# A change to a kernel

A Trainium2 kernel in Tile. Each change is traced through the code before it is run; then its result is given, and at the end why.

## The inputs

From the reference program:

~~~python
D_MODEL = 2048
BATCH = 1
SEQ = 256
DEPTH = 1
DEC_BATCH = 8
DEC_SEQ = 1
PAST_LEN = 2048
PAGE_SIZE = 128
BRANCH_W = D_MODEL // 2
N_BRANCH = 3
R_HEAD = 64
R_HEADS = BRANCH_W // R_HEAD
R_LORA_W = 64
R_LORA_A = 64
R_LORA_G = 64
R_GN_EPS = 64e-5
R_COLS = 3 * BRANCH_W + R_LORA_W + R_LORA_A + R_LORA_G
R_SPLITS = [BRANCH_W, 2 * BRANCH_W, 3 * BRANCH_W, 3 * BRANCH_W + R_LORA_W, 3 * BRANCH_W + R_LORA_W + R_LORA_A]
M_HEADS = 4
M_DK = BRANCH_W // M_HEADS
M_DV = BRANCH_W // M_HEADS
CONV_W = 4
M_COLS = 4 * BRANCH_W + 2 * M_HEADS
M_SPLITS = [2 * BRANCH_W, 3 * BRANCH_W, 3 * BRANCH_W + M_HEADS, 3 * BRANCH_W + 2 * M_HEADS]
G_HEADS = 4
G_DK = BRANCH_W // (2 * G_HEADS)
G_DV = BRANCH_W // G_HEADS
G_LR = 16
G_GATE_NORM = 16.0
G_COLS = 2 * G_HEADS * G_DK + 2 * BRANCH_W + G_LR
G_SPLITS = [G_HEADS * G_DK, 2 * G_HEADS * G_DK, 2 * G_HEADS * G_DK + BRANCH_W, 2 * G_HEADS * G_DK + BRANCH_W + G_LR]
GATE_COLS = N_BRANCH * D_MODEL
CHUNK = 64
EPS = 1e-6
~~~

The reference program's inputs, by name, type and shape:

~~~text
x_prompt: float32 [1, 256, 2048]
x_sample: float32 [8, 1, 2048]
state_rwkv_shift: float32 [1, 8, 3264]
state_rwkv_wkv: float32 [1, 8, 16, 64, 64]
state_mlstm_conv: float32 [1, 8, 3, 2048]
state_mlstm_C: float32 [1, 8, 4, 256, 256]
state_mlstm_n: float32 [1, 8, 4, 256]
state_mlstm_m: float32 [1, 8, 4]
state_gla_S: float32 [1, 8, 4, 128, 256]
norm1_g: float32 [1, 2048]
w_in: float32 [1, 2048, 16600]
gate_b: float32 [1, 3, 2048]
rwkv_mu: float32 [1, 3264]
rwkv_w0: float32 [1, 1024]
rwkv_w2: float32 [1, 64, 1024]
rwkv_a0: float32 [1, 1024]
rwkv_a2: float32 [1, 64, 1024]
rwkv_g2: float32 [1, 64, 1024]
rwkv_k_k: float32 [1, 1024]
rwkv_k_a: float32 [1, 1024]
rwkv_r_k: float32 [1, 16, 64]
rwkv_ln_g: float32 [1, 1024]
rwkv_ln_b: float32 [1, 1024]
mlstm_conv_w: float32 [1, 4, 2048]
mlstm_conv_b: float32 [1, 2048]
mlstm_i_b: float32 [1, 4]
mlstm_f_b: float32 [1, 4]
mlstm_norm_g: float32 [1, 1024]
gla_a2: float32 [1, 16, 512]
gla_a_b: float32 [1, 512]
gla_norm_g: float32 [1, 1024]
w_branch: float32 [1, 3, 1024, 2048]
w_out: float32 [1, 2048, 2048]
norm2_g: float32 [1, 2048]
ffn_w_gu: float32 [1, 2048, 11264]
ffn_w_down: float32 [1, 5632, 2048]
final_norm_g: float32 [2048]
~~~

## The kernel

This version passes the check below. Parts that the changes do not touch are left out, as marked.

~~~python
from contextlib import ExitStack
import numpy as np
import concourse.bass as bass
from concourse import mybir
F32 = mybir.dt.float32
F32R = mybir.dt.float32r
U8 = mybir.dt.uint8
AF = mybir.ActivationFunctionType
ALU = mybir.AluOpType
AX = mybir.AxisListType
PSUM = bass.MemoryType.PSUM
DRAM = bass.MemoryType.DRAM
P = 128
T = 256
B = 8
N = T + B
D = 2048
KD = D // P
BW = 1024
D_FF = 5632
EXP_HALF = float(np.exp(-0.5))
INV = 28
WARM = 2
LAST = 4
R0, M0, G0, GT0 = 0, 3264, 7368, 10456
LV = [1, 2, 4, 8, 16, 32, 64]
VEC = {}
NV = 0
for _n, _w in (("n1", 16), ("n2", 16), ("nf", 16), ("gb", 48), ("mu", 26), ("w0", 8), ("a0", 8), ("kk", 8),
               ("ka", 8), ("rk", 8), ("lg", 8), ("lb", 8), ("cw", 64), ("cb", 16), ("mn", 8), ("gab", 4),
               ("gn", 8), ("ib", 1), ("fb", 1), ("e6", 1), ("e64", 1)):
    VEC[_n] = NV
    NV += _w
CST = {}
NC = 0
# ... lines 36 to 38 left out
def _groups():
    two = [(0, 4), (4, 4), (8, 4), (12, 4)]
    def win(name, c0):
        g.append((name, "w_in", [(c0, 256)], two))
    def gates(n):
        for _ in range(n):
            j, c = todo.pop(0)
            win(("gate", j, c), GT0 + D * j + 256 * c)
    g = [("S", "w_in", None, [(0, 2), (2, 2)] + two[1:])]
    todo = [(j, c) for j in range(3) for c in range(8)]
    gla = []
    for q in range(2):
        gla += [(("g", i, q), G0 + 512 * i + 256 * q) for i in range(2)]
        for h in (2 * q, 2 * q + 1):
            gla += [(("g", 2, h), G0 + 1024 + 256 * h), (("g", 3, h), G0 + 2064 + 256 * h)]
    for q in range(4):
        for i in range(3):
            win(("r", i, q), R0 + i * BW + 256 * q)
        gates(1)
        for i, off in enumerate((0, 1024, 2048, 3080)):
            win(("m", i, q), M0 + off + 256 * q)
            if i % 2:
                gates(1)
    for i, (name, c0) in enumerate(gla):
        win(name, c0)
        if i % 3 == 2:
            gates(1)
    gates(len(todo))
    for c in range(8):
        for j in range(3):
            g.append((("br", j, c), ("w_branch", j), [(256 * c, 256)], [(0, 4), (4, 4)]))
    for c in range(8):
        g.append((("out", c), "w_out", [(256 * c, 256)], two))
    for hf in range(2):
        for f in range(22):
            ff = 22 * hf + f
            g.append((("gu", ff), "ffn_w_gu", [(128 * ff, 128), (D_FF + 128 * ff, 128)], two))
        for c in range(8):
            g.append((("down", hf, c), "ffn_w_down", [(256 * c, 256)],
                      [(22 * hf + k, n) for k, n in ((0, 4), (4, 4), (8, 4), (12, 4), (16, 3), (19, 3))]))
    return g
def _feat(v):
    v = np.asarray(v)
    v = v.reshape(v.shape[:-1] + (-1, P))
    return np.ascontiguousarray(np.moveaxis(np.moveaxis(v, -1, 0), -1, 1))
def _pad_r(v):
    out = np.zeros(v.shape[:-1] + (26 * P,), np.float32)
    out[..., :3264] = v
    return out
# ... lines 88 to 98 left out
    for _, mat, cols, units in groups:
# ... lines 100 to 113 left out
    def put(n, v):
        v = v.reshape(P, -1)
        vecs[:, VEC[n]:VEC[n] + v.shape[1]] = v
# ... lines 117 to 132 left out
    def cput(n, v):
        cst[:v.shape[0], CST[n]:CST[n] + v.shape[1]] = v
    same = (r[:, None] // 64 == r[None, :] // 64).astype(f32)
# ... lines 136 to 168 left out
def _rows(s):
    b, h, k, _ = s.shape
    return np.ascontiguousarray(s.reshape(b, h, k, 2, P).transpose(1, 4, 0, 3, 2))
def _cols(s):
    h, _, b, _, k = s.shape
    return s.transpose(2, 0, 4, 3, 1).reshape(b, h, k, 256)
OUTS = {
# ... lines 176 to 190 left out
def _unfeat(v):
    return np.ascontiguousarray(v.transpose(2, 1, 0).reshape(v.shape[2], -1))
# ... lines 193 to 196 left out
    cs = r["o_cs"].transpose(3, 2, 1, 0).reshape(B, 2, 2048)
    sw = r["o_swkv"].reshape(2, 8, B, 64, 64).transpose(2, 1, 0, 3, 4).reshape(B, 16, 64, 64)
    pw = r["o_pwkv"].reshape(2, 64, 8, 64).transpose(2, 0, 3, 1).reshape(1, 1, 16, 64, 64)
# ... lines 200 to 207 left out
def body(tc, a, stop=None):
    nc = tc.nc
    act, vec, pe, pool = nc.scalar, nc.vector, nc.tensor, nc.gpsimd
    ctx = ExitStack()
    def sb(name, bufs=1, **kw):
        return tc.tile_pool(name=name, bufs=bufs, **kw)
    def tt(out, x, y, op):
        vec.tensor_tensor(out=out, in0=x, in1=y, op=op)
    def stt(out, x, s, y, op0, op1):
        vec.scalar_tensor_tensor(out=out, in0=x, scalar=s, in1=y, op0=op0, op1=op1)
    def af(out, x, f, bias=0.0, scale=1.0):
        act.activation(out=out, in_=x, func=f, bias=bias, scale=scale)
    def mm(out, lhsT, rhs, start=True, stop=True):
        pe.matmul(out, lhsT=lhsT, rhs=rhs, start=start, stop=stop)
    MUL, ADD, SUB, MAX, MIN = ALU.mult, ALU.add, ALU.subtract, ALU.max, ALU.min
    with ctx:
        const = ctx.enter_context(sb("const"))
# ... lines 225 to 229 left out
        def mx():
            return psx.tile([P, 512], F32, tag="mx", name="mx")
        xh = xp.tile([P, KD, N], F32R, tag="xh", name="xh")
        xl = xp.tile([P, KD, N], F32R, tag="xl", name="xl")
        vecs = const.tile([P, NV], F32, name="vecs")
        nvec = const.tile([P, 72], F32, name="nvec")
        cst = const.tile([P, NC], F32, name="cst")
        gm = const.tile([P, len(LV), P], U8, name="gm")
        ga = const.tile([P, 512], F32, name="ga")
        rsB = const.tile([P, N], F32, name="rsB")
        shT = const.tile([P, 26, B], F32, name="shT")
        cvT = const.tile([P, 16, 3, B], F32, name="cvT")
        nT = const.tile([P, 8, B], F32, name="nT")
        mT = const.tile([4, B], F32, name="mT")
        muS = const.tile([P, 26, B], F32, name="muS")
        omm = const.tile([P, 26], F32, name="omm")
        cvS = const.tile([P, 16, B], F32, name="cvS")
        sh_o = const.tile([P, 26, 9], F32, name="sh_o")
        cv_o = const.tile([P, 16, 11], F32, name="cv_o")
        def V(n, i=0, w=1):
            return vecs[:, VEC[n] + i:VEC[n] + i + w]
        def NVv(n, i=0, w=1):
            o = {"gb": 0, "w0": 48, "a0": 56, "ka": 64}[n] + i
            return nvec[:, o:o + w]
        def C(n, w=128):
            return cst[:, CST[n]:CST[n] + w]
        ident, bones, cen, ones = C("id"), C("bones"), C("cen"), C("ones")
        onesR = const.tile([P, P], F32R, name="onesR")
        bonesR = const.tile([P, P], F32R, name="bonesR")
        cenR = const.tile([P, P], F32R, name="cenR")
        groups = _groups()
        where = {}
        off = 0
        for name, _, _, units in groups:
# ... lines 264 to 266 left out
        def weights(name, k0, nk, soon):
            raw = wp.tile([P, 4, 256], F32, tag="raw", name="raw", bufs=3)
            wh = wp.tile([P, 4, 256], F32R, tag="wh", name="wh", bufs=3)
            wl = wp.tile([P, 4, 256], F32R, tag="wl", name="wl", bufs=3)
            o = where[name, k0]
            with tc.high_priority() if soon else ExitStack():
                nc.sync.dma_start(
                    out=raw[:, 0:nk, :],
                    in_=a["wst"][o:o + nk * P * 256].rearrange("(p k c) -> p k c", p=P, k=nk))
                act.copy(out=wh[:, 0:nk, :], in_=raw[:, 0:nk, :])
                tt(wl[:, 0:nk, :], raw[:, 0:nk, :], wh[:, 0:nk, :].bitcast(F32), SUB)
            return wh, wl
        gi = {g[0]: g for g in groups}
        def unit(name, ps, k0, nk, hi, lo, kof=0, soon=True):
            units = gi[name][3]
            wh, wl = weights(name, k0, nk, soon)
            for c in range(2):
                cs = slice(128 * c, 128 * c + 128)
                for k in range(nk):
                    kk = k0 + k - kof
                    first = k0 == units[0][0] and k == 0
                    last = k0 == units[-1][0] and k == nk - 1
                    o = ps[c][:, 0:N]
                    mm(o, wh[:, k, cs], hi[:, kk, :], first, False)
                    mm(o, wh[:, k, cs], lo[:, kk, :], False, False)
                    mm(o, wl[:, k, cs], hi[:, kk, :], False, last)
                fill()
        def pair():
            return [psw.tile([P, 512], F32, tag="ps", name="ps") for _ in range(2)]
        def project(name, hi, lo, kof=0):
            ps = pair()
            for k0, nk in gi[name][3]:
                unit(name, ps, k0, nk, hi, lo, kof)
            return ps
        mix, bg, tick, stores, every = {}, [], [0], [], [2]
        def store(out, in_):
            stores.append((out, in_))
        def fill():
            now, stores[:] = stores[:], []
            for o, i in now:
                nc.sync.dma_start(out=o, in_=i)
            for lane in list(mix):
                while mix[lane] and next(mix[lane][0], 0) == 0:
                    mix[lane].pop(0)
                if not mix[lane]:
                    del mix[lane]
            tick[0] += 1
            if tick[0] % every[0] == 0:
                step(1)
        def step(n):
            while n and bg:
                g = bg.pop(0)
                if next(g, 0) is None:
                    bg.append(g)
                    n -= 1
        def both(*gens):
            gens = list(gens)
            while gens:
                gens = [g for g in gens if next(g, 0) is None]
                yield
        def table(last):
            dep = mybir.DependencyInfo(mybir.DependencyClass.NoSync, mybir.DependencyReason.DATA)
            pl = act.preload_act_table_set("natural_log_exp_and_others")
            tc.add_manual_dep(pl.ins, last.ins.name, dep, reason="table set")
        def scaled(dst, ps):
            with tc.high_priority():
                for s in range(2):
                    tt(dst[:, s, :], ps[s][:, 0:N], rsB, MUL)
        def csplit(src, hl):
            hi, lo = hl
            act.copy(out=hi, in_=src)
            tt(lo, src, hi.bitcast(F32), SUB)
            return hl
        def csum(o, w, hl):
            mm(o, w, hl[0], True, False)
            mm(o, w, hl[1], False, True)
        def split(hi, lo, src):
            act.copy(out=hi, in_=src)
            tt(lo, src, hi.bitcast(F32), SUB)
        o_d = [dr.tile([P, 8, N], F32, name=f"o_d{j}") for j in range(3)]
        g_d = dr.tile([P, 48, N], F32, name="g_d")
        rq_d = dr.tile([B, BW], F32, name="rq_d")
        rk_d = dr.tile([B, BW], F32, name="rk_d")
        rg_d = dr.tile([B, 4, 3, P], F32, name="rg_d")
        nd = [dr.tile([4 * 16640 + 64], F32, name=f"nd{q}") for q in range(4)]
        xd = [[dr.tile([4 * 16640 + 64], F32, name=f"xd{q}{i}") for i in range(2)] for q in range(4)]
        def flat(t, o, ap):
            return bass.AP(tensor=t.tensor, offset=t.offset + o, ap=ap)
# ... lines 355 to 359 left out
        ip = ictx.enter_context(sb("in", side="right"))
        def first(k0, nk):
            t = ip.tile([P, 4, N], F32, tag="xs", name="xs", bufs=5)
            nc.sync.dma_start(out=t[:, 0:nk, :], in_=a["xT"][:, k0:k0 + nk, :])
            for k in range(nk):
                af(xh[:, k0 + k, :], t[:, k, :], AF.Identity, scale=V("n1", k0 + k))
                stt(xl[:, k0 + k, :], t[:, k, :], V("n1", k0 + k), xh[:, k0 + k, :].bitcast(F32), MUL, SUB)
            pool.tensor_tensor(out=t[:, 0:nk, :], in0=t[:, 0:nk, :], in1=t[:, 0:nk, :], op=MUL)
            while nk > 1:
                nk //= 2
                pool.tensor_tensor(out=t[:, 0:nk, :], in0=t[:, 0:nk, :], in1=t[:, nk:2 * nk, :], op=ADD)
            sqs.append(t)
        sqs = []
        nc.scalar.dma_start(out=vecs, in_=a["vecs"])
        nc.scalar.dma_start(out=cst, in_=a["cst"])
        nc.scalar.dma_start(out=shT, in_=a["shT"])
        psS, psR = pair(), pair()
        wu = ip.tile([P, 512], F32, name="wu")
        pool.memset(wu, 0.0)
        for _ in range(WARM):
            mm(psS[0], wu[:, 0:128], wu)
        for k0, nk in gi["S"][3]:
            first(k0, nk)
            unit("S", psS, k0, nk, xh, xl, soon=False)
            if k0 + nk == 16:
                ps = mx()
                for i, t in enumerate(sqs):
                    mm(ps[:, 0:N], ones, t[:, 0, :], i == 0, i == len(sqs) - 1)
            if k0 + nk in (4, 8, 12, 16):
                unit(("r", 0, 0), psR, k0 + nk - 4, 4, xh, xl, soon=False)
        af(rsB, ps[:, 0:N], AF.Ln, bias=V("e6"), scale=1.0 / D)
        af(rsB, rsB, AF.Exp, scale=-0.5)
        vec.tensor_scalar(out=omm, in0=V("mu", 0, 26), scalar1=-1.0, scalar2=1.0, op0=MUL, op1=ADD)
        tt(muS, shT, V("mu", 0, 26).unsqueeze(2).to_broadcast([P, 26, B]), MUL)
        LW = [rp.tile([P, BW], F32R, name=f"LW{i}") for i in range(3)]
        LX = [rp.tile([P, 2, N], F32R, name=f"LX{i}") for i in range(3)]
        H0, H1 = slice(0, 64), slice(64, 128)
        def setup():
            lw = ip.tile([P, BW], F32, tag="xs", name="lw", bufs=5)
            lgw = ip.tile([64, BW], F32, tag="xs", name="lgw", bufs=5)
            gf = ip.tile([P, len(LV), P], F32, tag="xs", name="gf", bufs=5)
            for t, n in ((lw, "lw"), (lgw, "lgw"), (cvT, "cvT"), (nT, "nT"), (mT, "mT"), (ga, "ga"), (gf, "gm")):
                nc.sync.dma_start(out=t, in_=a[n])
            for n, w in (("gb", 48), ("w0", 8), ("a0", 8), ("ka", 8)):
                vec.tensor_scalar(out=NVv(n, 0, w), in0=V(n, 0, w), scalar1=-1.0, scalar2=None, op0=MUL)
            for i, src, hh, hl in ((0, lw[H0], H0, H1), (1, lw[H1], H1, H0), (2, lgw, H0, H1)):
                act.copy(out=LW[i][hh], in_=src)
                tt(LW[i][hl], src, LW[i][hh].bitcast(F32), SUB)
            for t, n in ((onesR, ones), (bonesR, bones), (cenR, cen)):
                act.copy(out=t, in_=n)
            for j in range(3):
                w = V("cw", 16 * j, 16).unsqueeze(2).to_broadcast([P, 16, B])
                if j == 0:
                    tt(cvS, cvT[:, :, 0, :], w, MUL)
                else:
                    tmp = ip.tile([P, 16, B], F32, name="tmp")
# ... lines 416 to 420 left out
            zero = ip.tile([P, 520], F32, name="zero")
# ... lines 422 to 426 left out
        natR = keep.tile([P, 7, 64], F32, name="natR")
        uR = keep.tile([P, 64], F32, name="uR")
        svR = keep.tile([P, 7, 8, B], F32, name="svR")
        bonS = keep.tile([P, 8, B], F32, name="bonS")
        gS = keep.tile([P, 8, B], F32, name="gS")
        qS = keep.tile([P, 8, B], F32, name="qS")
        kS = keep.tile([P, 8, B], F32, name="kS")
        soS = keep.tile([P, 8, B], F32, name="soS")
        ogS = keep.tile([P, 8, B], F32, name="ogS")
        scS = keep.tile([P, 4, 24], F32, name="scS")
        vS = keep.tile([P, 2, 8, B], F32, name="vS")
        gkS = keep.tile([P, 4, 3, B], F32, name="gkS")
        pkS = keep.tile([P, 4, B], F32, name="pkS")
        IF = keep.tile([P, N], F32, name="IF")
        def w1(shape, name):
            return rp.tile(shape, F32, tag="w1", name=name, bufs=9)
        def wr(n=N):
            return tuple(rp.tile([P, n], F32R, tag="wr", name="wr", bufs=4) for _ in range(2))
        HS = (slice(0, 64), slice(64, 128))
        KS = (HS[1], HS[0])
        def shift(j, p, dst, rows=P):
            r = slice(0, rows)
            pm = rp.tile([P, T], F32, name="pm", bufs=2)
            pool.memset(pm[:, 0:1], 0.0)
            af(pm[r, 1:T], p[r, 0:T - 1], AF.Identity, scale=V("mu", j)[r])
            pool.tensor_copy(out=sh_o[:, j, :], in_=p[:, T - 1:N])
            stt(dst[r, 0:T], p[r, 0:T], omm[r, j:j + 1], pm[r, :], MUL, ADD)
            stt(dst[r, T:N], p[r, T:N], omm[r, j:j + 1], muS[r, j, :], MUL, ADD)
        def sigmoid(x):
            af(x, x, AF.Ln, bias=1.0)
            af(x, x, AF.Exp, scale=-1.0)
        def stack(i, x):
            t = LX[i]
            act.copy(out=t[H0, 0, :], in_=x)
            act.copy(out=t[H1, 0, :], in_=x)
            tt(t[H0, 1, :], x, t[H0, 0, :].bitcast(F32), SUB)
            act.copy(out=t[H1, 1, :], in_=t[H0, 1, :].bitcast(F32))
        def lowrank(o, i, cs):
            mm(o, LW[i][:, cs], LX[i][:, 0, :], True, False)
            mm(o, LW[i][:, cs], LX[i][:, 1, :], False, True)
        def r_small(ps):
            p = rp.tile([P, 2, N], F32, name="pp", bufs=2)
# ... lines 469 to 477 left out
            stack(0, xw)
            xa = w1([64, N], "xa")
            act.copy(out=xa, in_=xs0[64:128, :])
            stack(1, xa)
# ... lines 482 to 484 left out
        def r_pre(sts, p, r, k, v):
            cs = slice(p * P, p * P + P)
            sg = rp.tile([P, 2, N], F32, name="sg")
            yield
            pw = mx()
            lowrank(pw[:, 0:N], 0, cs)
            af(sg[:, 0, :], pw[:, 0:N], AF.Exp, bias=NVv("w0", p), scale=-1.0)
            pa = mx()
            lowrank(pa[:, 0:N], 1, cs)
            af(sg[:, 1, :], pa[:, 0:N], AF.Exp, bias=NVv("a0", p), scale=-1.0)
            sigmoid(sg)
            av = sg[:, 1, :]
            b = w1([P, T], "b")
            vec.tensor_tensor_scan(b, C("rst", T), sg[:, 0, 0:T], 0.0, MUL, ADD)
            W = rp.tile([P, 4, 65], F32, name="W", bufs=2)
            pool.memset(W[:, :, 0:1], 1.0)
            af(W[:, :, 1:65], b.rearrange("p (c t) -> p c t", c=4), AF.Exp, scale=-EXP_HALF)
            Wi = w1([P, T], "Wi")
            af(Wi, b, AF.Exp, scale=EXP_HALF)
            af(svR[:, 1, p, :], sg[:, 0, T:N], AF.Exp, scale=-EXP_HALF)
            sq = w1([P, N], "sq")
            af(sq, k, AF.Square, scale=V("kk", p))
            pn = mx()
            yield
            hl = csplit(sq, wr())
            yield
            yield
            csum(pn[:, 0:N], bonesR, hl)
            inv = w1([P, N], "inv")
            vec.tensor_scalar(out=inv, in0=pn[:, 0:N], scalar1=1e-24, scalar2=None, op0=MAX)
            af(inv, inv, AF.Ln)
            af(inv, inv, AF.Exp, scale=-0.5)
            kk = w1([P, N], "kk")
            stt(kk, k, V("kk", p), inv, MUL, MUL)
            t = w1([P, N], "t")
            af(t, av, AF.Identity, scale=V("ka", p), bias=NVv("ka", p))
            k2 = w1([P, N], "k2")
            stt(k2, t, 1.0, k, ADD, MUL)
            ka = w1([P, N], "ka")
            tt(ka, kk, av, MUL)
            rk = w1([P, N], "rk")
            stt(rk, r, V("rk", p), k2, MUL, MUL)
            hl = csplit(rk, wr())
            yield
            yield
            yield
            pb = mx()
            csum(pb[:, 0:N], bonesR, hl)
            bon = rp.tile([P, N], F32, name="bon", bufs=2)
            tt(bon, pb[:, 0:N], v, MUL)
            for i, x in ((0, r), (2, k2), (3, v), (4, kk), (5, ka)):
                pool.tensor_copy(out=svR[:, i, p, :], in_=x[:, T:N])
            pool.tensor_copy(out=bonS[:, p, :], in_=bon[:, T:N])
            def ch(x):
                return x[:, 0:T].rearrange("p (c t) -> p c t", c=4)
            PR = rp.tile([P, 4, 128], F32, name="PR", bufs=2)
            tt(PR[:, :, 0:64], ch(kk), W[:, :, 0:64], MUL)
            tt(PR[:, :, 64:128], ch(r), W[:, :, 1:65], MUL)
            QK = rp.tile([P, 4, 128], F32, name="QK")
# ... lines 544 to 548 left out
            A = []
            Nr = rp.tile([P, 4, 64], F32, name="Nr", bufs=2)
            for h in range(2):
# ... lines 552 to 554 left out
                Ah = rp.tile([P, 4, 128], F32, name=f"A{h}", bufs=2)
                act.copy(out=Nr[HS[h]], in_=pA[HS[h], :, 0:64])
                tt(Ah[KS[h], :, 0:64], pA[KS[h], :, 0:64],
                   C("ma")[KS[h], 0:64].unsqueeze(1).to_broadcast([64, 4, 64]), MUL)
                tt(Ah[:, :, 64:128], pA[:, :, 64:128], C("ma")[:, 64:128].unsqueeze(1).to_broadcast([P, 4, 64]), MUL)
                act.copy(out=Ah[HS[h], :, 0:64], in_=PR[HS[h], :, 0:64])
                A.append(Ah)
                yield
            pq = mx().rearrange("p (c t) -> p c t", c=4)
            for c in range(4):
                pe.transpose(pq[:, c, :], QK[:, c, :], ident)
            QKt = rp.tile([P, 4, 128], F32, name="QKt", bufs=2)
            act.copy(out=QKt, in_=pq)
            pv = mx()[:, 0:256].rearrange("p (c t) -> p c t", c=4)
            for c in range(4):
                mm(pv[64:128, c, :], v[0:64, 64 * c:64 * c + 64], ident[0:64, 0:64])
                mm(pv[0:64, c, :], v[64:128, 64 * c:64 * c + 64], ident[64:128, 64:128])
            UV = rp.tile([P, 2, 4, 64], F32, name="UV", bufs=2)
            act.copy(out=UV[64:128, 0], in_=pv[64:128])
            act.copy(out=UV[0:64, 1], in_=pv[0:64])
            sts.append(dict(W=W, Nr=Nr, PR=PR, A=A, QKt=QKt, UV=UV, bon=bon, p=p))
        def r_inverse(q, sts):
            for i, st in enumerate(sts):
                for h in range(2):
                    nc.sync.dma_start(out=flat(nd[q], (2 * i + h) * 16640, [[64, 64], [4160, 4], [1, 64]]),
                                      in_=st["Nr"][HS[h]])
            diag = [[1040, 64], [64, 16], [1, 16]]
            NS = rp.tile([64, 16, 16], F32, name="NS")
            nc.sync.dma_start(out=NS, in_=flat(nd[q], 0, diag))
            XS = rp.tile([64, 16, 16], F32, name="XS")
            pool.memset(XS, 0.0)
            pool.memset(XS.rearrange("p s t -> p (s t)")[:, 0:256:17], 1.0)
            for t in range(15, 0, -1):
                tm = w1([64, 16, 16], "tm")
                n = 16 - t
                tt(tm[:, 0:t, 0:n], NS[:, 0:t, t:t + 1].to_broadcast([64, t, n]),
                   XS[:, t:t + 1, t:16].to_broadcast([64, t, n]), MUL)
                tt(XS[:, 0:t, t:16], XS[:, 0:t, t:16], tm[:, 0:t, 0:n], SUB)
            XTS = w1([64, 16, 16], "XTS")
            vec.tensor_copy(out=XTS, in_=XS.rearrange("p s t -> p t s"))
            for i, src in enumerate((XS, XTS)):
                nc.sync.dma_start(out=flat(xd[q][i], 0, diag), in_=src)
            for i, st in enumerate(sts):
                for j, nm in enumerate(("X", "XT")):
                    x = rp.tile([P, 4, 64], F32, name=nm, bufs=2)
                    for h in range(2):
                        nc.sync.dma_start(out=x[64 * h:64 * h + 64],
                                          in_=flat(xd[q][j], (2 * i + h) * 16640, [[64, 64], [4160, 4], [1, 64]]))
                    st[nm] = x
        def r_mix(q, x):
            sts = []
            for s in range(2):
                yield from r_pre(sts, 2 * q + s, *x[s])
            r_inverse(q, sts)
            for _ in range(INV):
                yield
            yield from both(*(r_post(st) for st in sts))
        def r_post(st):
# ... lines 613 to 620 left out
            GT = w1([P, 4, 64], "GT")
# ... lines 622 to 633 left out
            G2 = rp.tile([P, 4, 32], F32, name="G2", bufs=2)
# ... lines 635 to 648 left out
            for c in range(4):
# ... lines 650 to 654 left out
                RH = rp.tile([P, 64], F32, name="RH", bufs=2)
                vec.tensor_copy(out=RH, in_=pr[:, 0:64])
                if c:
                    SW = rp.tile([P, 64], F32, name="SW", bufs=2)
# ... lines 659 to 673 left out
                if c == 3:
                    S = rp.tile([P, 64], F32, name="S", bufs=2)
# ... lines 676 to 707 left out
        def pipeline(jobs):
            live = []
            for j in jobs:
                live = [x for x in live if next(x, 0) is None]
                next(j)
                live.append(j)
                yield
            while live:
                live = [x for x in live if next(x, 0) is None]
                yield
        def dot(out, x, y):
            tm = sp.tile([P, 256], F32, name="dot", bufs=2)
            vec.tensor_tensor_reduce(out=tm[:, 0:x.shape[1]], in0=x, in1=y, scale=1.0, scalar=0.0, op0=MUL, op1=ADD,
                                     accum_out=out)
        def r_sample():
            tt(svR[:, 6], svR[:, 0], svR[:, 1], MUL)
            pn = mx()[:, 0:448].rearrange("p (i d) -> p i d", i=7)
            for i in range(7):
                for h in HS:
                    mm(pn[h, i, :], svR[h, i].rearrange("p a b -> p (a b)"), ident[h, h])
            act.copy(out=natR, in_=pn)
            yield
            y = sp.tile([P, 64], F32, name="y")
            S = {}
            def part(v0, j, dst):
                if j == 4:
                    S[v0] = sp.tile([P, 16, 64], F32, tag="ct", name="Ss", bufs=4)
                    nc.sync.dma_start(out=S[v0], in_=a["wkv"][:, v0:v0 + 16, :])
                yield
                tm = sp.tile([P, 16, 64], F32, tag="pr", name="tms", bufs=4)
                pool.tensor_tensor(out=tm, in0=S[v0], in1=natR[:, j:j + 1, :].to_broadcast([P, 16, 64]), op=MUL)
                yield
                vec.tensor_reduce(out=dst[:, v0:v0 + 16], in_=tm, axis=AX.X, op=ADD)
            yield from pipeline(part(v0, j, dst) for v0 in range(0, 64, 16) for j, dst in ((4, uR), (6, y)))
            sc = sp.tile([P, 2], F32, name="sc")
            for i, j in ((0, 5), (1, 2)):
                tm = sp.tile([P, 64], F32, name="tmr")
# ... lines 745 to 752 left out
            o = sp.tile([P, 64], F32, name="os")
# ... lines 754 to 758 left out
            sq = sp.tile([P, 64], F32, name="sqs")
# ... lines 760 to 763 left out
            rs = sp.tile([P, 64], F32, name="rss")
# ... lines 765 to 775 left out
        def m_gates():
# ... lines 777 to 790 left out
            yield
            Fc = w1([4, T], "Fc")
            vec.tensor_tensor_scan(Fc, C("ones")[0:4, 0:1].to_broadcast([4, T]), lf[:, 0:T], 0.0, MUL, ADD)
            u = w1([4, T], "u")
            tt(u, ig[:, 0:T], Fc, SUB)
            M = w1([4, T], "M")
            vec.tensor_tensor_scan(M, u, u, 0.0, MAX, MAX)
            RW = mp.tile([4, 512], F32, name="RW")
            vec.tensor_scalar(out=RW[:, 0:T], in0=M, scalar1=-1.0, scalar2=None, op0=MUL)
            tt(M, M, Fc, ADD)
            af(RW[:, T:512], M, AF.Exp, scale=-1.0)
# ... lines 802 to 805 left out
            for s in range(2):
                pe.transpose(pu[:, 4 * s:4 * s + 4], u[:, 128 * s:128 * s + 128], ident[0:4, 0:4])
            ut = mp.tile([P, 8], F32, name="ut")
            act.copy(out=ut, in_=pu[:, 0:8])
            RS = mp.tile([4, 24], F32, name="RS")
            lm = mp.tile([4, B], F32, name="lm")
            mn = mp.tile([4, B], F32, name="mnew")
# ... lines 813 to 820 left out
            RSm = mp.tile([4, 4, 24], F32, name="RSm")
# ... lines 822 to 828 left out
        def w2(shape, name):
            return mp.tile(shape, F32, tag="w2", name=name, bufs=7)
        def m_conv(i, h, ps):
            acc = mp.tile([P, 2, N], F32, name=f"cv{i}")
# ... lines 833 to 846 left out
            else:
                stt(acc, acc, 1.0 / 16, e, MUL, MUL)
            pool.tensor_copy(out=(qS, kS)[i][:, 2 * h:2 * h + 2, :], in_=acc[:, :, T:N])
            return acc
        def m_head(h, gates, q, k, vf, so):
            RW, ut = gates["RW"], gates["ut"]
            sel = ident[0:4, h:h + 1].to_broadcast([4, P])
            pb = mx()
            mm(pb, sel, RW)
            bc = w2([P, 512], "bc")
            act.copy(out=bc, in_=pb)
            yield
            E = w2([P, 384], "E")
            af(E[:, 0:256], bc[:, 0:256], AF.Exp, bias=ut[:, h:h + 1])
            af(E[:, 256:384], bc[:, 128:256], AF.Exp, bias=ut[:, 4 + h:5 + h])
            for o in (0, 256):
                pool.affine_select(out=E[:, o:o + 128], in_=E[:, o:o + 128], pattern=[[1, 128]],
                                   compare_op=ALU.is_ge, fill=0.0, base=0, channel_multiplier=-1)
            pt = mx().rearrange("p (s v) -> p s v", s=2)
# ... lines 866 to 877 left out
            SE = w2([P, 384], "SE")
# ... lines 879 to 889 left out
            den = mp.tile([P, T], F32, name="den")
# ... lines 891 to 895 left out
            wc = mp.tile([P, 2], F32, name="wc")
# ... lines 897 to 916 left out
        def row(t, o, ap):
            return bass.AP(tensor=t.tensor, offset=t.offset + o, ap=[[0, P]] + ap)
        def to_rows(src, dst, n):
            for o in range(0, n, 4):
                pv = mx()
                m = min(4, n - o)
                for j in range(m):
                    pe.transpose(pv[0:B, 128 * j:128 * j + 128], src(o + j), ident)
                vr = sp.tile([B, 512], F32, name="vr", bufs=2)
                act.copy(out=vr[:, 0:128 * m], in_=pv[0:B, 0:128 * m])
                store(dst(128 * o, 128 * m), vr[:, 0:128 * m])
        def b4(x):
            return x.unsqueeze(2).to_broadcast([P, 4, 2, B])
        def m_sample():
            aS, wS, eS = (scS[:, :, 8 * i:8 * i + 8] for i in range(3))
            pr = sp.tile([P, 8, 16], F32, name="prs")
            tt(pr[:, :, 0:8], qS, kS, MUL)
            tt(pr[:, :, 8:16], qS, nT, MUL)
            kw = sp.tile([P, 8, B], F32, name="kws")
            k4 = kw.rearrange("p (h j) b -> p h j b", h=4)
            tt(k4, kS.rearrange("p (h j) b -> p h j b", h=4), b4(wS), MUL)
            nn = sp.tile([P, 8, B], F32, name="nn")
# ... lines 939 to 949 left out
            wqk = sp.tile([P, 4, B], F32, name="wqk")
            tt(wqk, pq[:, :, 0:8], wS, MUL)
            dn = sp.tile([P, 4, B], F32, name="dn")
# ... lines 953 to 955 left out
            tt(dn, dn, eS, MAX)
            vec.reciprocal(out=dn, in_=dn)
            yield
            num = sp.tile([P, 4, B, 2], F32, name="num")
            qb = {}
            def part(h, b):
                if b == 0:
                    qb[h] = sp.tile([P, B, 256], F32, tag="qb", name="qb", bufs=2)
                    nc.sync.dma_start(out=qb[h], in_=row(rq_d, 256 * h, [[BW, B], [1, 256]]))
                Ct = sp.tile([P, 2, 2, 256], F32, tag="ct", name="Ct", bufs=4)
                nc.sync.dma_start(out=Ct, in_=a["mC"][h, :, b:b + 2])
                yield
                for i in range(2):
                    for j in range(2):
                        dot(num[:, h, b + i, j:j + 1], Ct[:, i, j, :], qb[h][:, b + i, :])
            yield from pipeline(part(h, b) for h in range(4) for b in range(0, B, 2))
            v4 = vS[:, 0].rearrange("p (h j) b -> p h j b", h=4)
            nm = sp.tile([P, 4, 2, B], F32, name="nm")
            t2 = sp.tile([P, 4, 2, B], F32, name="t2")
# ... lines 975 to 983 left out
            rs = sp.tile([P, 4, B], F32, name="mrs")
# ... lines 985 to 992 left out
        def head_out(pl, nb, hh, gate, g, h, dst):
            sq = pl.tile([P, 2, T], F32, tag="w2", name="hsq", bufs=nb)
# ... lines 995 to 999 left out
            rs = pl.tile([P, T], F32, name="hrs")
# ... lines 1001 to 1006 left out
        def g_head(gp, h, qk, vf, og):
            pz = mx()
            mm(pz[:, 0:N], ga[96:112, P * h:P * h + P], IF[96:112, :])
            z = gp.tile([P, N], F32, name="z")
            vec.tensor_scalar(out=z, in0=pz[:, 0:N], scalar1=V("gab", h), scalar2=0.0, op0=ADD, op1=MIN)
            e = gp.tile([P, N], F32, name="e")
# ... lines 1013 to 1016 left out
            b = gp.tile([P, T], F32, name="gb")
            vec.tensor_tensor_scan(b, C("ones")[:, 0:1].to_broadcast([P, T]), z[:, 0:T], 0.0, MUL, ADD)
# ... lines 1019 to 1026 left out
            A = gp.tile([P, 4, 128], F32, tag="w2", name="gA", bufs=6)
# ... lines 1028 to 1034 left out
            def level(l, bl):
                nb = T // (2 * bl)
                def v3(x):
                    return x.rearrange("p (n x) -> p n x", n=nb)
                d = gp.tile([P, T], F32, name="gd", bufs=3)
# ... lines 1040 to 1043 left out
                sc = scs[l] = gp.tile([P, T], F32, name="gsc", bufs=3)
# ... lines 1045 to 1064 left out
            Vt = gp.tile([P, 2, 256], F32, tag="w2", name="gVt", bufs=6)
# ... lines 1066 to 1073 left out
            oo = gp.tile([P, 2, T], F32, tag="w2", name="goo", bufs=6)
            act.copy(out=oo, in_=po)
            bl = gp.tile([P, 1], F32, name="gbl")
            act.mul(out=bl, in_=b[:, T - 1:T], mul=1.0 / 16)
            d = gp.tile([P, T], F32, name="gd", bufs=3)
# ... lines 1079 to 1085 left out
            kt = gp.tile([P, 2, 128], F32, name="gkt")
# ... lines 1087 to 1091 left out
            Sn = gp.tile([P, 256], F32, name="gSn")
# ... lines 1093 to 1095 left out
        def g_sample(h):
            yield
            to_rows(lambda j: gkS[:, h, j, :], lambda o, n: rg_d[:, h].rearrange("b i k -> b (i k)"), 3)
            pk = mx()
            mm(pk[:, 0:B], ones, pkS[:, h, :])
            qks = sp.tile([P, B], F32, name="qks", bufs=2)
            act.copy(out=qks, in_=pk[:, 0:B])
            yield
            yield
            qb = sp.tile([P, B, P], F32, tag="qb", name="gqb", bufs=2)
            nc.sync.dma_start(out=qb, in_=row(rg_d, 384 * h, [[1536, B], [1, P]]))
            num = sp.tile([P, B, 2], F32, name="gnum", bufs=2)
            St = [sp.tile([P, 4, 2, P], F32, tag="ct", name="St", bufs=4) for _ in range(2)]
            for i in range(2):
                nc.sync.dma_start(out=St[i], in_=a["gS"][h, :, 4 * i:4 * i + 4])
            yield
            for b in range(B):
                for j in range(2):
                    dot(num[:, b, j:j + 1], St[b // 4][:, b % 4, j, :], qb[:, b, :])
                if b == 3:
                    yield
            yield
            o = sp.tile([P, 2, B], F32, name="go", bufs=2)
            t2 = sp.tile([P, 2, B], F32, name="gt2", bufs=2)
# ... lines 1120 to 1126 left out
            rs = sp.tile([P, B], F32, name="grs", bufs=2)
# ... lines 1128 to 1134 left out
        def gate(j, c):
            ps = project(("gate", j, c), xh, xl)
            sg = gtp.tile([P, 2, N], F32, name="sgate", bufs=2)
            scaled(sg, ps)
            for s in range(2):
                af(sg[:, s, :], sg[:, s, :], AF.Exp, scale=-1.0, bias=NVv("gb", 16 * j + 2 * c + s))
            sigmoid(sg)
            store(g_d[:, 16 * j + 2 * c:16 * j + 2 * c + 2, :], sg)
        def r_group(q):
            x = [[], []]
            for i, n in enumerate("rkv"):
# ... lines 1146 to 1148 left out
                p = rp.tile([P, 2, N], F32, name="pp", bufs=2)
                scaled(p, ps)
                for s in range(2):
                    t = rp.tile([P, N], F32, tag=f"xs_{n}", name=f"xs_{n}", bufs=2)
# ... lines 1153 to 1155 left out
        def m_group(h):
            q, k = (m_conv(i, h, project(("m", i, h), xh, xl)) for i in range(2))
            ps = project(("m", 2, h), xh, xl)
            vf = mp.tile([P, 2, N], F32, name="vf")
# ... lines 1160 to 1162 left out
            so = mp.tile([P, 2, N], F32, name="so")
# ... lines 1164 to 1169 left out
        def g_part(i, x):
            ps = project(("g", i, x), xh, xl)
            if i == 0:
                gl_["qk"] = [gp.tile([P, 2, N], F32, name="gqk", bufs=4) for _ in range(2)]
            if i == 2:
                gl_["v"] = gp.tile([P, 2, N], F32, name="gvf", bufs=2)
                scaled(gl_["v"], ps)
                pool.tensor_copy(out=vS[:, 1, 2 * x:2 * x + 2, :], in_=gl_["v"][:, :, T:N])
            elif i == 3:
                og = gp.tile([P, 2, N], F32, name="gog", bufs=2)
                ex = gp.tile([P, 2, N], F32, tag="w2", name="gex", bufs=6)
# ... lines 1181 to 1193 left out
        for name, _, _, _ in groups[1:]:
# ... lines 1195 to 1222 left out
        mh = ep.tile([P, KD, N], F32R, name="mh")
        ml = ep.tile([P, KD, N], F32R, name="ml")
# ... lines 1225 to 1227 left out
        for j in range(3):
            oh.append(dp.tile([P, 8, N], F32R, name=f"oh{j}"))
            ol.append(dp.tile([P, 8, N], F32R, name=f"ol{j}"))
            for c in range(0, 8, 2):
                of = dp.tile([P, 2, N], F32, name="of", bufs=2)
# ... lines 1233 to 1236 left out
        for c in range(8):
            m = dp.tile([P, 2, N], F32, name="mrg", bufs=2)
            for j in range(3):
                sg = dp.tile([P, 2, N], F32, name="sgl", bufs=4)
# ... lines 1241 to 1251 left out
        x1 = fp.tile([P, KD, N], F32, name="x1")
        gh = xp.tile([P, KD, N], F32R, tag="xh", name="gh")
        gl = xp.tile([P, KD, N], F32R, tag="xl", name="gl")
        ss = fp.tile([P, N], F32, name="ss")
        def square_sum(c):
            sq = fp.tile([P, N], F32, name="sq2", bufs=2)
            if c == 0:
                af(ss, x1[:, c, :], AF.Square)
            else:
                af(sq, x1[:, c, :], AF.Square)
                tt(ss, ss, sq, ADD)
        def rstd(dst, *more):
            ps = mx()
            for i, t in enumerate((ss,) + more):
                mm(ps[:, 0:N], ones, t, i == 0, i == len(more))
            af(dst, ps[:, 0:N], AF.Ln, bias=V("e6"), scale=1.0 / D)
            af(dst, dst, AF.Exp, scale=-0.5)
        for c in range(8):
            xr = fp.tile([P, 2, N], F32, name="xr", bufs=2)
            nc.sync.dma_start(out=xr, in_=a["xT"][:, 2 * c:2 * c + 2, :])
            ps = project(("out", c), mh, ml)
            for s in range(2):
                k = 2 * c + s
                tt(x1[:, k, :], xr[:, s, :], ps[s][:, 0:N], ADD)
                t = fp.tile([P, N], F32, name="xg", bufs=2)
# ... lines 1277 to 1281 left out
        def new_C(h, b):
            Cb = fp.tile([P, 2, 2, 256], F32, name="Cb", bufs=3)
            nc.sync.dma_start(out=Cb, in_=a["mC"][h, :, b:b + 2])
            kb = fp.tile([P, 2, 256], F32, name="kb", bufs=2)
            nc.sync.dma_start(out=kb, in_=row(rk_d, BW * b + 256 * h, [[BW, 2], [1, 256]]))
            yield
            kv = fp.tile([P, 2, 2, 256], F32, name="kv", bufs=2)
# ... lines 1289 to 1297 left out
        def new_S(h, b):
            Sb = fp.tile([P, 2, 2, P], F32, name="Sb", bufs=3)
            nc.sync.dma_start(out=Sb, in_=a["gS"][h, :, b:b + 2])
            kb = fp.tile([P, 2, 2, P], F32, tag="kb", name="kgb", bufs=2)
            nc.sync.dma_start(out=kb, in_=row(rg_d, 1536 * b + 384 * h + 128, [[1536, 2], [1, 256]]))
            yield
            kv = fp.tile([P, 2, 2, P], F32, tag="kv", name="kvg", bufs=2)
# ... lines 1305 to 1311 left out
        def new_W(v0):
            S = fp.tile([P, 8, 64], F32, tag="Sb", name="Ss", bufs=3)
            nc.sync.dma_start(out=S, in_=a["wkv"][:, v0:v0 + 8, :])
            def along(j):
                return natR[:, j:j + 1, :].to_broadcast([P, 8, 64])
            def col(x):
                return x[:, v0:v0 + 8].unsqueeze(2).to_broadcast([P, 8, 64])
            yield
            tm = fp.tile([P, 8, 64], F32, tag="kb", name="tms", bufs=2)
# ... lines 1321 to 1327 left out
        def later():
            yield from pipeline(new_C(h, b) for h in range(4) for b in range(0, B, 2))
            yield from pipeline(new_S(h, b) for h in range(4) for b in range(0, B, 2))
            yield from pipeline(new_W(v0) for v0 in range(0, 64, 8))
# ... lines 1332 to 1334 left out
        for hf in range(2):
            ah = ap_.tile([P, 22, N], F32R, name="ah")
            al = ap_.tile([P, 22, N], F32R, name="al")
            for f in range(22):
                ps = project(("gu", 22 * hf + f), gh, gl)
                if hf + f == 0:
                    rs = fp.tile([P, N], F32, name="rs2", bufs=2)
                    rstd(rs)
                t = fp.tile([P, 2, N], F32, name="gut", bufs=2)
                for s in range(2):
                    tt(t[:, s, :], ps[s][:, 0:N], rs, MUL)
                sl = fp.tile([P, N], F32, name="sil", bufs=2)
# ... lines 1347 to 1351 left out
            for c in range(8):
                ps = project(("down", hf, c), ah, al, 22 * hf)
                for s in range(2):
                    k = 2 * c + s
                    tt(x1[:, k, :], x1[:, k, :], ps[s][:, 0:N], ADD)
                    if hf:
                        if c < 7:
                            square_sum(k)
                        else:
                            sq = fp.tile([P, N], F32, name="sq2", bufs=2)
# ... lines 1362 to 1366 left out
        rs = fp.tile([P, N], F32, name="rs2", bufs=2)
# ... lines 1368 to 1372 left out
def kernel(**inputs):
# ... lines 1374 to 1379 left out
    for n, v in arrays.items():
        a[n] = nc.dram_tensor(n, v.shape, mybir.dt.from_np(v.dtype), kind="ExternalInput").ap()
    for n, s in OUTS.items():
        a[n] = nc.dram_tensor(n, s, F32, kind="ExternalOutput").ap()
# ... lines 1384 to 1388 left out
~~~

## The check

Each version is built for the chip and then run in the instruction-level simulator with its race detector on. The run must end, and the outputs must be finite and agree with the reference within bounds. A version can fail by a data race, a semaphore race, a deadlock, NaN or inf, wrong values, a read of memory that it has not written, or a refusal by the build. The simulator fills memory that was never written with NaN and refuses most reads of bytes that still belong to an earlier tile. Tile gives a tile its slot at its first write; tiles of one tag take their slots in the order in which the code first writes them, while other ready work may be reordered; a deadlock over slots is found when the kernel is built.

## Change 1, to the kernel above

~~~diff
--- before.py
+++ after.py
@@ -20,7 +20,7 @@
 D_FF = 5632
 EXP_HALF = float(np.exp(-0.5))
 INV = 28
-WARM = 2
+CT = 5
 LAST = 4
 R0, M0, G0, GT0 = 0, 3264, 7368, 10456
 LV = [1, 2, 4, 8, 16, 32, 64]
@@ -257,6 +257,7 @@
         onesR = const.tile([P, P], F32R, name="onesR")
         bonesR = const.tile([P, P], F32R, name="bonesR")
         cenR = const.tile([P, P], F32R, name="cenR")
+        identR = const.tile([36, 4], F32R, name="identR")
         groups = _groups()
         where = {}
         off = 0
@@ -374,10 +375,6 @@
         nc.scalar.dma_start(out=cst, in_=a["cst"])
         nc.scalar.dma_start(out=shT, in_=a["shT"])
         psS, psR = pair(), pair()
-        wu = ip.tile([P, 512], F32, name="wu")
-        pool.memset(wu, 0.0)
-        for _ in range(WARM):
-            mm(psS[0], wu[:, 0:128], wu)
         for k0, nk in gi["S"][3]:
             first(k0, nk)
             unit("S", psS, k0, nk, xh, xl, soon=False)
@@ -405,7 +402,7 @@
             for i, src, hh, hl in ((0, lw[H0], H0, H1), (1, lw[H1], H1, H0), (2, lgw, H0, H1)):
                 act.copy(out=LW[i][hh], in_=src)
                 tt(LW[i][hl], src, LW[i][hh].bitcast(F32), SUB)
-            for t, n in ((onesR, ones), (bonesR, bones), (cenR, cen)):
+            for t, n in ((onesR, ones), (bonesR, bones), (cenR, cen), (identR[0:4], ident[0:4, 0:4]), (identR[32:36], ident[32:36, 32:36])):
                 act.copy(out=t, in_=n)
             for j in range(3):
                 w = V("cw", 16 * j, 16).unsqueeze(2).to_broadcast([P, 16, B])
@@ -485,47 +482,44 @@
         def r_pre(sts, p, r, k, v):
             cs = slice(p * P, p * P + P)
             sg = rp.tile([P, 2, N], F32, name="sg")
-            yield
-            pw = mx()
+            sq = w1([P, N], "sq")
+            af(sq, k, AF.Square, scale=V("kk", p))
+            hl = csplit(sq, wr())
+            yield
+            pw, pa = mx(), mx()
             lowrank(pw[:, 0:N], 0, cs)
+            lowrank(pa[:, 0:N], 1, cs)
             af(sg[:, 0, :], pw[:, 0:N], AF.Exp, bias=NVv("w0", p), scale=-1.0)
-            pa = mx()
-            lowrank(pa[:, 0:N], 1, cs)
             af(sg[:, 1, :], pa[:, 0:N], AF.Exp, bias=NVv("a0", p), scale=-1.0)
             sigmoid(sg)
+            yield
+            pn = mx()
+            csum(pn[:, 0:N], bonesR, hl)
+            inv = w1([P, N], "inv")
+            vec.tensor_scalar(out=inv, in0=pn[:, 0:N], scalar1=1e-24, scalar2=None, op0=MAX)
+            af(inv, inv, AF.Ln)
+            af(inv, inv, AF.Exp, scale=-0.5)
             av = sg[:, 1, :]
             b = w1([P, T], "b")
             vec.tensor_tensor_scan(b, C("rst", T), sg[:, 0, 0:T], 0.0, MUL, ADD)
+            t = w1([P, N], "t")
+            af(t, av, AF.Identity, scale=V("ka", p), bias=NVv("ka", p))
+            k2 = w1([P, N], "k2")
+            stt(k2, t, 1.0, k, ADD, MUL)
+            rk = w1([P, N], "rk")
+            stt(rk, r, V("rk", p), k2, MUL, MUL)
+            hl = csplit(rk, wr())
+            kk = w1([P, N], "kk")
+            stt(kk, k, V("kk", p), inv, MUL, MUL)
+            ka = w1([P, N], "ka")
+            tt(ka, kk, av, MUL)
+            yield
             W = rp.tile([P, 4, 65], F32, name="W", bufs=2)
             pool.memset(W[:, :, 0:1], 1.0)
             af(W[:, :, 1:65], b.rearrange("p (c t) -> p c t", c=4), AF.Exp, scale=-EXP_HALF)
             Wi = w1([P, T], "Wi")
             af(Wi, b, AF.Exp, scale=EXP_HALF)
             af(svR[:, 1, p, :], sg[:, 0, T:N], AF.Exp, scale=-EXP_HALF)
-            sq = w1([P, N], "sq")
-            af(sq, k, AF.Square, scale=V("kk", p))
-            pn = mx()
-            yield
-            hl = csplit(sq, wr())
-            yield
-            yield
-            csum(pn[:, 0:N], bonesR, hl)
-            inv = w1([P, N], "inv")
-            vec.tensor_scalar(out=inv, in0=pn[:, 0:N], scalar1=1e-24, scalar2=None, op0=MAX)
-            af(inv, inv, AF.Ln)
-            af(inv, inv, AF.Exp, scale=-0.5)
-            kk = w1([P, N], "kk")
-            stt(kk, k, V("kk", p), inv, MUL, MUL)
-            t = w1([P, N], "t")
-            af(t, av, AF.Identity, scale=V("ka", p), bias=NVv("ka", p))
-            k2 = w1([P, N], "k2")
-            stt(k2, t, 1.0, k, ADD, MUL)
-            ka = w1([P, N], "ka")
-            tt(ka, kk, av, MUL)
-            rk = w1([P, N], "rk")
-            stt(rk, r, V("rk", p), k2, MUL, MUL)
-            hl = csplit(rk, wr())
-            yield
             yield
             yield
             pb = mx()
@@ -565,13 +559,13 @@
                 pe.transpose(pq[:, c, :], QK[:, c, :], ident)
             QKt = rp.tile([P, 4, 128], F32, name="QKt", bufs=2)
             act.copy(out=QKt, in_=pq)
-            pv = mx()[:, 0:256].rearrange("p (c t) -> p c t", c=4)
-            for c in range(4):
-                mm(pv[64:128, c, :], v[0:64, 64 * c:64 * c + 64], ident[0:64, 0:64])
-                mm(pv[0:64, c, :], v[64:128, 64 * c:64 * c + 64], ident[64:128, 64:128])
+            pv = mx()[:, 0:256].rearrange("p (c t) -> p c t", c=2)
+            for c in range(2):
+                pe.transpose(pv[:, c, :], v[:, 128 * c:128 * c + 128], ident)
             UV = rp.tile([P, 2, 4, 64], F32, name="UV", bufs=2)
-            act.copy(out=UV[64:128, 0], in_=pv[64:128])
-            act.copy(out=UV[0:64, 1], in_=pv[0:64])
+            for h in range(2):
+                for c in range(2):
+                    act.copy(out=UV[KS[h], h, c::2, :], in_=pv[HS[c], :, HS[h]])
             sts.append(dict(W=W, Nr=Nr, PR=PR, A=A, QKt=QKt, UV=UV, bon=bon, p=p))
         def r_inverse(q, sts):
             for i, st in enumerate(sts):
@@ -731,7 +725,7 @@
             S = {}
             def part(v0, j, dst):
                 if j == 4:
-                    S[v0] = sp.tile([P, 16, 64], F32, tag="ct", name="Ss", bufs=4)
+                    S[v0] = sp.tile([P, 16, 64], F32, tag="ct", name="Ss", bufs=CT)
                     nc.sync.dma_start(out=S[v0], in_=a["wkv"][:, v0:v0 + 16, :])
                 yield
                 tm = sp.tile([P, 16, 64], F32, tag="pr", name="tms", bufs=4)
@@ -795,10 +789,13 @@
             tt(u, ig[:, 0:T], Fc, SUB)
             M = w1([4, T], "M")
             vec.tensor_tensor_scan(M, u, u, 0.0, MAX, MAX)
-            RW = mp.tile([4, 512], F32, name="RW")
-            vec.tensor_scalar(out=RW[:, 0:T], in0=M, scalar1=-1.0, scalar2=None, op0=MUL)
+            RW = mp.tile([36, 512], F32R, name="RW")
+            nM, eM = w1([4, T], "nM"), w1([4, T], "eM")
+            vec.tensor_scalar(out=nM, in0=M, scalar1=-1.0, scalar2=None, op0=MUL)
             tt(M, M, Fc, ADD)
-            af(RW[:, T:512], M, AF.Exp, scale=-1.0)
+            af(eM, M, AF.Exp, scale=-1.0)
+            for i, x in enumerate((nM, eM)):
+                csplit(x, [RW[r:r + 4, T * i:T * i + T] for r in (0, 32)])
             store(a["o_pm"], M[:, T - 1:T])
             yield
             yield
@@ -850,9 +847,9 @@
             return acc
         def m_head(h, gates, q, k, vf, so):
             RW, ut = gates["RW"], gates["ut"]
-            sel = ident[0:4, h:h + 1].to_broadcast([4, P])
             pb = mx()
-            mm(pb, sel, RW)
+            for r in (0, 32):
+                mm(pb, identR[r:r + 4, h:h + 1].to_broadcast([4, P]), RW[r:r + 4, :], r == 0, r > 0)
             bc = w2([P, 512], "bc")
             act.copy(out=bc, in_=pb)
             yield
@@ -962,8 +959,9 @@
                 if b == 0:
                     qb[h] = sp.tile([P, B, 256], F32, tag="qb", name="qb", bufs=2)
                     nc.sync.dma_start(out=qb[h], in_=row(rq_d, 256 * h, [[BW, B], [1, 256]]))
-                Ct = sp.tile([P, 2, 2, 256], F32, tag="ct", name="Ct", bufs=4)
+                Ct = sp.tile([P, 2, 2, 256], F32, tag="ct", name="Ct", bufs=CT)
                 nc.sync.dma_start(out=Ct, in_=a["mC"][h, :, b:b + 2])
+                yield
                 yield
                 for i in range(2):
                     for j in range(2):
@@ -1105,7 +1103,7 @@
             qb = sp.tile([P, B, P], F32, tag="qb", name="gqb", bufs=2)
             nc.sync.dma_start(out=qb, in_=row(rg_d, 384 * h, [[1536, B], [1, P]]))
             num = sp.tile([P, B, 2], F32, name="gnum", bufs=2)
-            St = [sp.tile([P, 4, 2, P], F32, tag="ct", name="St", bufs=4) for _ in range(2)]
+            St = [sp.tile([P, 4, 2, P], F32, tag="ct", name="St", bufs=CT) for _ in range(2)]
             for i in range(2):
                 nc.sync.dma_start(out=St[i], in_=a["gS"][h, :, 4 * i:4 * i + 4])
             yield
~~~

### Trace

1. The hunks, in order.
- `WARM` removed, `CT = 5` added.
- `identR`, [36, 4] F32R, new in `const`.
- `wu`, its memset and two warm-up matmuls into `psS[0]` removed.
- `setup` copies two 4×4 blocks of `ident` into `identR[0:4]` and `identR[32:36]`.
- `r_pre` reordered: tags `w1` (9 slots), `wr` (4), `mx`; yields moved.
- `pv`: eight matmuls become two transposes into [P, 2, 128]; four copies into `UV`.
- `Ss`, `Ct`, `St`: tag `ct` goes from 4 to 5 slots.
- `RW` becomes [36, 512] F32R, filled by `csplit` from new `w1` tiles `nM`, `eM`.
- `m_head`: one matmul into `pb` becomes two accumulating ones, operands at partitions 0 and 32.
- `m_sample.part`: one more yield.

2. Warm-up removed. Does `psS` lose its clearing? In `unit`, `first = k0 == units[0][0] and k == 0` gives `start=True` to the first matmul into each of `ps[0]`, `ps[1]`, for k0 = 0. The wait that vanishes is memset to matmul; no reader of `wu` remains.

3. `r_pre` dataflow. `sq` needs only `k`; `inv` follows `csum(pn..., hl)`; `hl` is rebound to the split of `rk` after that `csum`; `kk` follows `inv`; `ka` follows `kk` and `av`; `W`, `Wi` follow `b`. Every name is written before its first read, with the same arithmetic. `w1` order: sq, inv, b, t, k2, rk, kk, ka, Wi, nine tiles as before, against 9 slots. `wr`: two pairs, 4 slots; the first pair is now held over two yields and read by `csum` in the third segment. `pw, pa` can hold two `mx` slots at once, each freed by its own `af`; the line giving `psx` its slot count is left out, as are the other lanes' interleavings.

4. `pv` and `UV` by index. Old: `UV[64+i, 0, c, j] = v[j, 64c+i]` and `UV[i, 1, c, j] = v[64+j, 64c+i]`. New: `pv[t, c', f] = v[f, 128c'+t]`. The copy `UV[KS[h], h, c::2, :] <- pv[HS[c], :, HS[h]]` gives chunk c+2c' the value `v[64h+j, 128c'+64c+i]`, and 128c'+64c = 64(c+2c'). For h=0, c=0: chunks 0, 2 to partitions 64–127; h=1, c=1: chunks 1, 3 from columns 64–127, 192–255 to partitions 0–63. Values agree, and all of `UV[64:128, 0]`, `UV[0:64, 1]` is written. The transposes write 256 fp32 columns of one bank from one full tile and do not accumulate. The copies shift by 64 partitions on ScalarE with one input, the form of `act.copy(out=xa, in_=xs0[64:128, :])`.

5. Tag `ct`. All three users change together. Each tile is 1024 fp32, 4 KiB per partition, so growth is 4 KiB; `RW` stays 2 KiB per partition. The total cannot be formed from the printed lines. With the extra yield, job n loads `Ct` at trip n, idles at n+1, runs its dots at n+2: three live of 5 slots. `qb` (2 slots): h=0 loads at job 0, last read by job 3 at trip 5; h=2 loads at trip 8 into the freed slot. No cycle here.

6. `identR`. `ident[32:36, 32:36]` is a 4×4 identity on partitions 32–35, written to `identR[32:36]`. Partitions 4–31 stay unwritten, and `identR[r:r + 4, h:h + 1]` for r = 0, 32 never touches them. The call site of `setup` is left out.

7. `RW` writes. For i = 0: `hi = RW[0:4, 0:256]`, `lo = RW[32:36, 0:256]`; i = 1 takes columns 256–511. `act.copy(out=hi, in_=src)`, then `tt(lo, src, hi.bitcast(F32), SUB)`. Both VectorE inputs start at partition 0, so the different-quadrant hang and the start-partition refusal do not apply; the output alone starts at 32, a quadrant start. All 512 columns of both row groups are written before `m_head` reads. `nM` reads `M` before `tt(M, M, Fc, ADD)` overwrites it, both on VectorE with Tile's dependency. `w1` gains two tiles in `m_gates`: Fc, u, M, nM, eM plus unseen ones; the count against 9 cannot be completed.

8. `m_head` values. r = 0: `start=True, stop=False`, K = 4, M = 128, N = 512, output `pb`, a whole 2 KiB bank on all four quadrants. r = 32: `start=False, stop=True`, adds onto the same 128 × 512 elements, whose bits the first set. The sum is hi + lo of row h, which is the intended broadcast, provided the two writes do not overlap in time.

9. What orders those two writes? The first matmul's operands start at SBUF partition 0, the second's at 32. The Trainium skill, "TensorE: Matmul & The Clock Gate", states that the row tile comes from where the operands start, and that small-K matmuls in distinct row groups run concurrently, starting a few ns apart; in-order start and end does not keep them from overlapping. The Trainium skill, "PSUM — Partial Sum Buffer", states that different row tiles cannot access one bank at the same time, that software must synchronise them, and that two such writes into one bank × quadrant raise the collision error at 4 or more fp32 columns. Here K = 4 puts both in the 32-row mode, tiles 0 and 1, with 512 columns into the same bank and the same four quadrants. They are neighbours on TensorE: the `for r in (0, 32)` loop has no yield and no instruction between them. Tile gives two TensorE instructions on one bank queue order only. The second waits on its inputs `RW[32:36]` and `identR[32:36]`, written long before, and on nothing from the first. No printed line separates them.

10. Does the passing code contradict this? Its removed `pv` matmuls used row tiles 0 and 64 in one bank, but wrote partitions 64–127 and 0–63, disjoint quadrants; `pn[h, i, :]` in `r_sample` likewise writes `h` from row tile `h`. The new pair is the only printed one where two row tiles share quadrants, so the suspicion stands. It arises at h = 0 and for every head.

11. Operand legality of the pair. The stationary operand is F32R with a step-0 broadcast to 128 columns, output from partition 0, tile rows at 0 and 32, both permitted starts. Whether the build accepts an accumulation group that changes row tile, or a broadcast F32R stationary operand, the Trainium skill does not say.

12. Weighing. Steps 2–7 close or rest on unseen slot and space counts; a build refusal for space (4 KiB more) or a slot deadlock would come earlier but is only possible. The pair of matmuls into `pb` is unordered across row tiles in one bank × quadrant on every schedule. The forecast is that the version builds and the race detector reports a PSUM bank conflict in the first `m_head`.

Verdict before the run: it fails with a data race (chance of passing: 22 in 100).

### Result

The version failed with a data race.

~~~text
PsumBankConflict: PSUM bank conflict (core 0): PE WRITE(mx_1862) and the earlier PE WRITE(mx_1862) both use PSUM bank 7, partitions 0-31, and nothing orders them: the earlier instruction is PE instruction #931 and engine PE is only synchronized with PE instructions through #870. PSUM collision: two Tensor Engine matmuls from different row tiles (stationary operands at SBUF partitions 0 and 32, tiling mode 32x128) write the same PSUM bank quadrant (partitions 0-127 and 0-127) without ordering. The PE array runs different row tiles of one tiling mode concurrently; on trn2 this is NRT error 1004 (PSUM_COLLISION) at 4 or more fp32 columns per matmul and silently wrong sums at 1-2 columns.
Prior Instruction I-1863 :  PE Matmult out=[dt.float32@mx_1862_set:[[512, 128], [1, 512]]] in=[dt.float32r@RW_914_set:[[512, 4], [1, 512]], dt.float32r@identR_92_set:[[4, 4], [0, 128]]] start_tensor_calc=True stop_tensor_calc=False tile_size=(32, 128) tile_position=(0, 0) 
Current Instruction I-1864 :  PE Matmult out=[dt.float32@mx_1862_set:[[512, 128], [1, 512]]] in=[dt.float32r@RW_914_set+16384:[[512, 4], [1, 512]], dt.float32r@identR_92_set+128:[[4, 4], [0, 128]]] start_tensor_calc=False stop_tensor_calc=True tile_size=(32, 128) tile_position=(32, 0)  update:S[PE_49]+=14
~~~

## Trying a fix

Step 9 found this fault: I-1863 and I-1864 are the `r == 0` and `r == 32` matmuls into one `pb`, at tile positions (0, 0) and (32, 0), in bank 7. One matmul over all 36 rows, with rows 4–31 zeroed, leaves no pair.

~~~diff
--- before.py
+++ after.py
@@ -403,5 +403,5 @@
                 act.copy(out=LW[i][hh], in_=src)
                 tt(LW[i][hl], src, LW[i][hh].bitcast(F32), SUB)
-            for t, n in ((onesR, ones), (bonesR, bones), (cenR, cen), (identR[0:4], ident[0:4, 0:4]), (identR[32:36], ident[32:36, 32:36])):
+            for t, n in ((onesR, ones), (bonesR, bones), (cenR, cen), (identR, ident[0:36, 0:4]), (identR[32:36], ident[32:36, 32:36])):
                 act.copy(out=t, in_=n)
             for j in range(3):
@@ -791,4 +791,5 @@
             vec.tensor_tensor_scan(M, u, u, 0.0, MAX, MAX)
             RW = mp.tile([36, 512], F32R, name="RW")
+            act.copy(out=RW, in_=ident[0:36, 127:128].to_broadcast([36, 512]))
             nM, eM = w1([4, T], "nM"), w1([4, T], "eM")
             vec.tensor_scalar(out=nM, in0=M, scalar1=-1.0, scalar2=None, op0=MUL)
@@ -849,6 +850,5 @@
             RW, ut = gates["RW"], gates["ut"]
             pb = mx()
-            for r in (0, 32):
-                mm(pb, identR[r:r + 4, h:h + 1].to_broadcast([4, P]), RW[r:r + 4, :], r == 0, r > 0)
+            mm(pb, identR[:, h:h + 1].to_broadcast([36, P]), RW)
             bc = w2([P, 512], "bc")
             act.copy(out=bc, in_=pb)
~~~

One matmul with K = 36 sums rows h and 32+h, so `pb` still gets hi + lo and no second row tile writes it. Rows 4–31 are zero in both operands, so no unwritten NaN enters. No tile grows. The overlapping writes to `RW` and `identR` are ordered by Tile. What remains is build acceptance of the broadcast copy and any later fault, likely none, that the first error hid. Chance of passing: 82 in 100.

The patched version passed the check.

The run confirms that the build accepts the broadcast copy and the K = 36 matmul and that the outputs agree; the patched version was not run on a chip. The patch cures the fault, since `pb` now has one writer. It gives up the two-matmul accumulation and adds two waits: the `csplit` writes follow the zeroing of `RW`, and the copy into `identR[32:36]` follows the wider one.

## Why change 1 failed

The rule that decides the case is in the Trainium skill, "PSUM — Partial Sum Buffer": two TensorE writes from different row tiles of one tiling mode must not meet unordered in one bank and quadrant. Before the change `m_head` wrote `pb` with one matmul, so no second row tile was there. The matmuls into `pv` and `pn[h, i, :]` changed row tile too, but wrote disjoint partition halves. By that page a chip would return error 1004 (not run on a chip).

The trace in hindsight. Step 9 decided it, and step 10 holds with it. One sentence of step 4 is false, without effect on the verdict: not all four `UV` copies shift by 64 partitions. Since `KS[h]` is the other half from `HS[h]`, only the two with h = c shift, while h = 0, c = 1 stays on partitions 64–127 and h = 1, c = 0 on 0–63. The first result settles step 11 for the build: it accepted the broadcast F32R stationary operand and the group that changes row tile. It also settles the slot and space doubts of steps 3, 5 and 7, which rested on left-out lines: the build found room and no slot deadlock. The patched version keeps the other hunks and passed with them together, which bears out the `UV` indices of step 4 in the simulator. Step 6 left the call site of `setup` unseen; the pass shows that `identR` was written before its reads.

To carry over. When a change leaves matmuls, accumulating or not, whose small-K operands start at different partitions (here 0 and 32), check whether they fall in different row tiles of one tiling mode and write the same PSUM bank and quadrant with nothing that orders them; TensorE queue order does not separate such writes.
